# A change to a kernel

A Trainium2 kernel in raw Bass. Each change is traced through the code before it is run; then its result is given, and at the end why.

## The inputs

From the reference program:

~~~python
D_MODEL = 1024
BATCH = 1
SEQ = 512
DEPTH = 1
D_MIX = D_MODEL
D_CONV = D_MIX // 2
CONV_GROUPS = 8
CONV_GROUP_DIM = D_CONV // CONV_GROUPS
CONV_WIDTH = 3
GDN_HEADS = 4
GDN_HEAD_DIM = (D_MIX - D_CONV) // GDN_HEADS
GDN_WIDTH = GDN_HEADS * GDN_HEAD_DIM
GDN_CONV_WIDTH = 4
GDN_CHUNK = 64
D_FF = 2816
NORM_EPS = 1e-6
D_IN_PROJ = 3 * D_CONV + 4 * GDN_WIDTH + 2 * GDN_HEADS
DEPTH_2 = 2
N_A_LAYERS = DEPTH_2 // 2
N_B_LAYERS = DEPTH_2 - N_A_LAYERS
MEM_LEN = 256
MEM_HEADS = 4
MEM_HEAD_DIM = 64
MEM_W = MEM_HEADS * MEM_HEAD_DIM
MIX_W = D_MODEL
MAIN_W = MIX_W - MEM_W
GLA_HEADS = 4
GLA_DV = MAIN_W // GLA_HEADS
GLA_DK = GLA_DV // 2
GLA_RANK = 16
GLA_GATE_NORM = 16.0
GLA_CHUNK = 16
NSA_HEADS = 12
NSA_GROUPS = 4
NSA_HEAD_DIM = MAIN_W // NSA_HEADS
NSA_REP = NSA_HEADS // NSA_GROUPS
CMP_BLOCK = 32
CMP_STRIDE = 16
CMP_HIDDEN = 128
SEL_BLOCK = 64
SEL_TOPK = 16
WINDOW = 512
Q_BLOCK = 64
REL_BUCKETS = 32
REL_MAX_DIST = 128
FFN_DIM = 2816
EPS = 1e-6
def setup_inputs(seed=0):
    out = dict(first_inputs(seed))
    for name, value in second_inputs(seed + 1).items():
        if name != "x":
            out[name + "_2"] = value
    return out
def setup_inputs(seed=0):
    import zlib
    import numpy as np
    out = dict(_drawn_inputs(seed))
    spreads = {}
    factors = {'gdn_A_log': 2.868,
     'gdn_dt_bias': 8.0,
     'gdn_out_norm': 3.243,
     'norm_mix_2': 4.145,
     'norm_mem_2': 8.0,
     'norm_ffn_2': 4.966,
     'conv_b_2': 8.0,
     'gla_b_gate_2': 8.0,
     'gla_out_norm_2': 8.0,
     'kv_norm_2': 8.0,
     'cmp_pos_2': 16.49,
     'cmp_b1_2': 64.0,
     'cmp_b2_2': 200.0,
     'final_norm_2': 22.635,
     'rel_bias_2': 3.527}
    for name, (base, spread) in spreads.items():
        noise = np.random.default_rng([zlib.crc32(name.encode()), seed]).standard_normal(out[name].shape)
        drawn = base * np.exp(spread * noise) if base else spread * noise
        out[name] = jnp.asarray(drawn.astype(out[name].dtype))
    for name, factor in factors.items():
        out[name] = (out[name] * factor).astype(out[name].dtype)
    return out
~~~

## The kernel

This version passes the check below. Parts that the changes do not touch are left out, as marked.

~~~python
import concourse.bass as bass
import numpy as np
from concourse import mybir
from contextlib import ExitStack
ALU = mybir.AluOpType
ACT = mybir.ActivationFunctionType
AX = mybir.AxisListType.X
F32 = mybir.dt.float32
F32R = mybir.dt.float32r
I32 = mybir.dt.int32
P = 128
S = 512
D = 1024
KD = D // P
TT = S // P
# ... lines 16 to 38 left out
class Plan:
    def __init__(self, stages):
        self.order = stages
        self.stages = {s.name: s for s in stages}
# ... lines 43 to 52 left out
            s.before = {t["bank"]: bank_last[t["bank"]] for t in s.tiles if t["bank"] in bank_last}
            for t, tile in enumerate(s.tiles):
                bank_last[tile["bank"]] = (tile["by"], self.evac(s, s.iters - 1, t))
# ... lines 56 to 64 left out
    def ahead(self, s, i, j, by):
# ... lines 66 to 73 left out
        at = max(k for k, (u, _) in enumerate(s.segments) if u == t)
        return CREDIT_PE + s.seg0 + i * len(s.segments) + at + 1
    def used(self, s, i, j):
        at = max(k for k, (_, p) in enumerate(s.segments) if p == j)
# ... lines 78 to 88 left out
    at, first = {}, 0
    for name, n in names:
        at[name] = (first, n)
# ... lines 92 to 96 left out
def build(nc, A, out):
    with ExitStack() as ctx:
        sems = {}
        def sem(name):
            if name not in sems:
                sems[name] = ctx.enter_context(nc.semaphore(name))
            return sems[name]
# ... lines 104 to 113 left out
        ident = sb("ident", [P, P])
# ... lines 115 to 117 left out
        lvl = sb("lvl", [P, 7, P])
# ... lines 119 to 124 left out
        R = 2048
# ... lines 126 to 135 left out
        m_hi = nc.alloc_sbuf_tensor_at("m_hi", [P, 2, S], F32R, offset=at_arena + 4 * (7 * R + R // 2))
        m_lo = nc.alloc_sbuf_tensor_at("m_lo", [P, 2, S], F32R, offset=at_arena + 4 * 7 * R)
        m_hi_f = m_hi[:].bitcast(F32)
        def region(a, n=1):
            return arena[:, a * R:(a + n) * R]
# ... lines 141 to 146 left out
        bank = [ctx.enter_context(nc.psum_tensor(f"bank{b}", [P, S], F32)) for b in range(8)]
        def panel(w, k, c0, cols, step=0, row0=0, nrow=P, first=0, pitch=None, part=0):
            def src(i):
# ... lines 150 to 152 left out
        def features(b, j, cols, at, width=P, k=KD, nk=P, x0=0, by="dve"):
# ... lines 154 to 164 left out
            tiles = [{"bank": m, "rows": P, "cols": S, "token": False, "by": "dve",
                      "terms": [(f, P, m * P, P, f) for f in range(NF)]} for m in range(KD)]
# ... lines 167 to 192 left out
        stages = ffn(0, A["ffn1_w_in"][0], A["ffn1_w_out"][0], 0)
# ... lines 194 to 255 left out
        plan = Plan(stages)
# ... lines 257 to 269 left out
        def load_panels(sp, name, then={}):
            s = plan.stages[name]
            def body(i):
                for j, dmas in enumerate(s.panels):
# ... lines 274 to 279 left out
                    for held, first, shape, src in dmas:
                        k, cols, pitch = shape
                        if pitch:
                            dst = raw[held, s.slot[j], 0:k * pitch].rearrange("p (k n) -> p k n", n=pitch)
                            dst = dst[:, :, first:first + cols]
                        else:
                            dst = raw[held, s.slot[j], first:first + k * cols]
                            dst = dst.rearrange("p (k n) -> p k n", n=cols)
# ... lines 288 to 308 left out
        def split_hi(act, s, i, j):
# ... lines 310 to 314 left out
            hi, _ = split_halves(s, i, j)
# ... lines 316 to 329 left out
        def split_ahead(act, s, i, j):
            if isinstance(i, int) and i == 0 and j == 0 and s.name in SECOND_DONE:
                return
            if not isinstance(i, int):
                split_hi(act, *plan.ahead(s, i, j, 1))
            elif s.panel0 + i * len(s.panels) + j + 1 < plan.panels:
                q = plan.ahead(s, i, j, 1)
                if q[0].split:
                    split_hi(act, *q)
# ... lines 339 to 375 left out
                        if tile["bank"] in s.before:
# ... lines 377 to 380 left out
                    o = bank[tile["bank"]][0:width, :]
# ... lines 382 to 398 left out
                o = bank[tile["bank"]][:]
# ... lines 400 to 403 left out
        def dense_pe(pe, name, between=None, after={}, done=0):
# ... lines 405 to 426 left out
                    acc = bank[tile["bank"]]
                    earlier = [u for u in range(t) if s.tiles[u]["bank"] == tile["bank"]]
                    later = [u for u in range(t, len(s.tiles)) if s.tiles[u]["bank"] == tile["bank"]]
# ... lines 430 to 432 left out
                        if tile["bank"] in s.before:
# ... lines 434 to 480 left out
        def conv_up_act(act, name, evac, between, hook, extra={}):
# ... lines 482 to 500 left out
        def dense_act(act, name, evac, between=None, late=0, hook=None, extra={}):
            s = plan.stages[name]
            def body(i):
                fixed = isinstance(i, int)
                for j in range(len(s.panels)):
                    if s.split:
                        split_ahead(act, s, i, j)
                    wait = late if fixed and i == 0 else 0
                    if wait and j + 1 == wait:
                        hook()
                    for t, tile in enumerate(s.tiles):
                        end = max(term[0] for term in tile["terms"])
                        if end == j and j + 1 >= wait or end < j and j + 1 == wait:
                            evac(act, s, i, t)
                    if fixed and (i, j) in extra:
                        extra[i, j]()
            turns(act, s, body, late > 0, between)
        def conv_up_dve(dve, name, evac, between, hook, extra={}):
# ... lines 519 to 537 left out
        def dense_dve(dve, name, evac, between=None, late=0, hook=None, extra={}, ahead={}):
            s = plan.stages[name]
            def body(i):
                fixed = isinstance(i, int)
                for j in range(len(s.panels)):
                    if s.split:
                        lo_ahead(dve, s, i, j)
                    wait = late if fixed and i == 0 else 0
                    if wait and j + 1 == wait:
                        hook()
                    if fixed and (i, j) in ahead:
                        ahead[i, j]()
                    for t, tile in enumerate(s.tiles):
                        end = max(term[0] for term in tile["terms"])
                        if end == j and j + 1 >= wait or end < j and j + 1 == wait:
                            evac(dve, s, i, t)
                    if fixed and (i, j) in extra:
                        extra[i, j]()
            turns(dve, s, body, late > 0, between)
# ... lines 557 to 566 left out
        def g_split_dve(dve, k, f):
            dve.wait_ge(sem("g_hi"), NF * k + f + 1)
            _, lo, hi = g_home(k)
# ... lines 570 to 578 left out
        def down_dve(dve, k, scale, f_next, beside={}):
# ... lines 580 to 633 left out
        def nothing(eng, s, i, t):
# ... lines 635 to 666 left out
                b = bank[s.tiles[t]["bank"]][:].rearrange("p (o s) -> p o s", o=1)
# ... lines 668 to 680 left out
        def x_lo(dve, f, k):
            dve.wait_ge(sem("x_hi"), xbase(f) + k + 1)
            _, lo, hi = x_home(f)
            nc.vector.scalar_tensor_tensor(out=lo[:, k, :], in0=hT[:, k, :], scalar=gain(f, k), in1=hi[:, k, :],
                                           op0=ALU.mult, op1=ALU.subtract).then_inc(sem("x_ready"), 1)
        def square(act, r, k, ready, scale=1.0):
# ... lines 687 to 746 left out
        def load_sp(sp):
            for name, (first, n) in PAR_AT.items():
                if name == "ffn1_norm":
                    continue
                src = A[name]
# ... lines 752 to 860 left out
            nc.gpsimd.memset(v, 1.0).then_inc(sem("lvl"), 1)
            pool.wait_ge(sem("lvl"), 3 * n + 1)
            nc.gpsimd.affine_select(out=v, in_=v, compare_op=ALU.is_ge, fill=0.0, base=0,
                                    pattern=[[-2 * w, nb], [0, w]], channel_multiplier=1).then_inc(sem("lvl"), 1)
            pool.wait_ge(sem("lvl"), 3 * n + 2)
            nc.gpsimd.affine_select(out=v, in_=v, compare_op=ALU.is_ge, fill=0.0, base=w - 1,
                                    pattern=[[2 * w, nb], [0, w]], channel_multiplier=-1)\
              .then_inc(sem("lvl"), 1)
# ... lines 869 to 882 left out
        def beta_act(act):
            act.wait_ge(*stage_end("mix_ba")[0])
            nc.scalar.activation(ab[:, 0, :], ab[:, 0, :], ACT.Exp, scale=-1.0).then_inc(sem("decay_act"), 1)
# ... lines 886 to 892 left out
        def softplus_act(act):
            act.wait_ge(sem("decay_act"), 3)
            nc.scalar.activation(ab[:, 2, :], ab[:, 2, :], ACT.Exp, scale=-1.0).then_inc(sem("decay_act"), 1)
            act.wait_ge(sem("decay_act"), 4)
            nc.scalar.activation(ab[:, 2, :], ab[:, 2, :], ACT.Ln, bias=1.0).then_inc(sem("decay_act"), 1)
# ... lines 898 to 914 left out
            nc.vector.tensor_tensor(U[:, u, :], bank[s.tiles[t]["bank"]][:], rstd[:], ALU.mult)\
# ... lines 916 to 925 left out
        def squares(act, n, src):
            if n >= 2:
                act.wait_ge(sem("sum_mix"), n - 1)
            nc.scalar.activation(sq[:, n % 2, :], src, ACT.Square).then_inc(sem("sq_mix"), 1)
        def inverse_root(act, n, tile):
            act.wait_ge(sem("norm_mix"), n + 1)
            nc.scalar.activation(tile, tile, ACT.Exp, scale=-0.5).then_inc(sem("inv_mix"), 1)
# ... lines 933 to 935 left out
        def blocks(ap, n=4):
            return ap.rearrange("p (b c) -> p b c", b=n)
        def repeat(ap, n):
            return ap.unsqueeze(1).broadcast_to([P, n, P])
# ... lines 940 to 984 left out
        def columns_act(act):
# ... lines 986 to 990 left out
            nc.scalar.activation(col[:, EG, :], col[:, GC, :], ACT.Exp).then_inc(sem("cols"), 1)
            act.wait_ge(sem("gbc"), 4)
            nc.scalar.activation(col[:, GL, :].rearrange("p (h c) -> p h c", h=4),
                                 H4[:, GBC].rearrange("p h (c s) -> p h c s", s=P)[:, :, :, P - 1],
                                 ACT.Exp).then_inc(sem("cols"), 1)
        def last_column_act(act):
            act.wait_ge(sem("col_dl"), 1)
            nc.scalar.activation(col[:, DL, :], col[:, DL, :], ACT.Exp).then_inc(sem("cols"), 1)
        def decay_act(act):
            act.wait_ge(sem("dec_arg"), 16)
            nc.scalar.activation(B[:, DEC], B[:, DEC], ACT.Exp).then_inc(sem("dec_exp"), 1)
            act.wait_ge(sem("cols"), 4)
            nc.scalar.activation(H4[:, GBC], H4[:, GBC], ACT.Exp).then_inc(sem("gbc_exp"), 1)
# ... lines 1004 to 1149 left out
                nc.vector.tensor_tensor(H4[:, AT, h], bank[4 + h][:], H4[:, DEC, h], ALU.mult).then_inc(sem("at"), 1)
# ... lines 1151 to 1153 left out
        def key_rows_dve(dve, h):
            dve.wait_ge(sem("at"), 4)
# ... lines 1156 to 1158 left out
            for c in range(4):
                b = 4 * h + c
                src = bank[4 + 2 * (h % 2)][:, c * P:(c + 1) * P]
# ... lines 1162 to 1164 left out
        def mix_in_dve(dve):
# ... lines 1166 to 1185 left out
            dense_dve(dve, "mix_in", in_evac_dve, late=2, hook=lambda: (norm_dve(dve, 1), ba_evac_dve(dve)),
                      extra={(0, t): lambda fs=fs: [f() for f in fs] for t, fs in at.items()},
                      ahead={(0, 22): lambda: first_inverse_dve(dve, 2), (0, 23): lambda: key_rows_dve(dve, 1)})
# ... lines 1189 to 1195 left out
        def gdn_dve(dve):
            key_rows_dve(dve, 2)
            key_rows_dve(dve, 3)
            for n in range(1, LEVELS - 1):
                for g in range(4):
                    dve.wait_ge(sem("ty_sum"), 4 * (n - 1) + g + 1)
                    o = B[:, T0, 4 * g:4 * g + 4]
                    nc.vector.tensor_tensor(o, o, blocks(bank[2 + g % 2][:]), ALU.subtract).then_inc(sem("t_new"), 1)
# ... lines 1204 to 1214 left out
            for g in range(4):
                dve.wait_ge(sem("yt_sum"), g + 1)
                o = B[:, T1, 4 * g:4 * g + 4]
                nc.vector.tensor_tensor(o, o, blocks(bank[4 + g % 2][:]), ALU.subtract).then_inc(sem("tt_new"), 1)
# ... lines 1219 to 1222 left out
            def new_values(c):
                u = B[:, UU, c:16:4]
                if c == 0:
                    dve.wait_ge(sem("uw_sum"), 8)
                    dve.wait_ge(sem("uu"), 4)
                    nc.vector.tensor_copy(blocks(VN[:, 0]), u).then_inc(sem("vn"), 1)
# ... lines 1229 to 1274 left out
        def gdn_pool(pool):
# ... lines 1276 to 1279 left out
            for n in range(LEVELS):
# ... lines 1281 to 1285 left out
                for g in range(4):
                    nc.gpsimd.tensor_tensor(B[:, NM + n % 2, 4 * g:4 * g + 4], B[:, NT, 4 * g:4 * g + 4],
                                            repeat(lvl[:, n, :], 4), ALU.mult).then_inc(sem("nm"), 1)
# ... lines 1289 to 1326 left out
            pe.wait_ge(sem("at"), 4)
# ... lines 1328 to 1498 left out
        def mem_load(pool, l, after):
            pool.wait_ge(*after)
# ... lines 1501 to 1522 left out
        def mem_norm_act(act, l):
# ... lines 1524 to 1528 left out
            nc.scalar.activation(mem_rstd, mem_rstd, ACT.Exp, scale=-0.5).then_inc(sem("mem_act"), 1)
# ... lines 1530 to 1534 left out
        def copy_out(eng, by, dst, src, scale=1.0):
            if by == "act":
                nc.scalar.activation(dst, src, ACT.Copy, scale=scale).then_inc(sem("evac_act"), 1)
            else:
                nc.vector.tensor_copy(dst, src).then_inc(sem("evac_dve"), 1)
        def evac_scaled(place, by):
            def evac(dve, s, i, t):
# ... lines 1542 to 1544 left out
                dst, nrow, ncol, scale = place(i, t)
                src, mult = bank[s.tiles[t]["bank"]][0:nrow, 0:ncol], by[0:nrow]
                if len(dst.shape) == 3:
                    src, mult = one(src), one(mult)
                scaled(dst, src, scale, mult).then_inc(sem("evac_dve"), 1)
            return evac
        def evac_packed(heads, by, scale=1.0):
# ... lines 1552 to 1554 left out
                b = bank[s.tiles[t]["bank"]]
# ... lines 1556 to 1558 left out
        def evac_tokens(place, n):
            def evac(act, s, i, t):
                if s.tiles[t]["by"] != "act":
                    return
                if t == 0:
                    act.wait_ge(sem("rcol"), n)
                act.wait_ge(sem("pe_segment"), plan.full(s, i, t))
                dst, nrow, ncol, _ = place(i, t)
                nc.scalar.activation(dst, bank[s.tiles[t]["bank"]][0:nrow, 0:ncol], ACT.Copy,
                                     scale=rcol[:, t % TT:t % TT + 1]).then_inc(sem("evac_act"), 1)
            return evac
        def evac_to(by, place):
            def evac(eng, s, i, t):
# ... lines 1572 to 1574 left out
                dst, nrow, ncol, scale = place(i, t)
                src = bank[s.tiles[t]["bank"]][0:nrow, 0:ncol]
                if len(dst.shape) == 3:
                    src = src.rearrange("p (o s) -> p o s", o=1)
# ... lines 1579 to 1585 left out
        NROUND = 4
        def mem_round_pe(pe, l, r):
# ... lines 1588 to 1603 left out
            if 1 <= r <= NROUND:
# ... lines 1605 to 1608 left out
                for half in range(2):
                    pe.wait_ge(sem("m_scaled"), 4 * n + 2 * half + 2)
                    if n:
                        pe.wait_ge(sem("m_pt"), 2 * (n - 1) + half + 1)
# ... lines 1613 to 1618 left out
            if r >= 2:
# ... lines 1620 to 1622 left out
                pe.wait_ge(sem("m_pt"), 2 * n + 2)
# ... lines 1624 to 1634 left out
                last.then_inc(sem("m_out"), 1)
        def mem_round_act(act, l, r):
            if r < NROUND:
                n = NROUND * l + r
                for half in range(2):
                    act.wait_ge(sem("m_max"), 2 * n + half + 1)
                    if n >= 2:
                        act.wait_ge(sem("m_turned"), 2 * (n - 1))
                    for t in range(2):
                        u = 2 * half + t
                        nc.scalar.activation(mem_p[:, 4 * (r % 2) + u, :], bank[4 + half][:, t * M:(t + 1) * M],
                                             ACT.Exp, bias=mstat[:, r % 2, 0, u:u + 1], scale=0.125,
                                             accum_out=mstat[:, r % 2, 1, u:u + 1]).then_inc(sem("m_exp"), 1)
            if r >= 1:
                q = r - 1
                n = NROUND * l + q
                for half in range(2):
                    act.wait_ge(sem("m_turned"), 2 * n + half + 1)
                    if n >= 2:
                        act.wait_ge(sem("m_out"), n - 1)
                    nc.scalar.activation(mem_pt[:, 2 * (q % 2) + half, :], bank[6 + half][:], ACT.Copy)\
                      .then_inc(sem("m_pt"), 1)
        def mem_out_act(act, l, place):
            for j in range(2):
                act.wait_ge(sem("m_out"), NROUND * l + 2 * j + 2)
                nc.scalar.activation(place[:, j, :], bank[2 + j][:], ACT.Copy).then_inc(sem("x_hi"), 1)
# ... lines 1661 to 1679 left out
        def mem_out_dve(dve, l, base, place, hi):
            dve.wait_ge(sem("m_out"), NROUND * (l + 1))
            for j in range(2):
                dve.wait_ge(sem("x_hi"), base + j + 1)
# ... lines 1684 to 1686 left out
        gate_up = sb("gate_up", [16, 384])
        GDK, GDV, NH = 96, 192, 4
        gq = region(0)[0:GDK].rearrange("p (h s) -> p h s", s=S)
        gk = region(1)[0:GDK].rearrange("p (h s) -> p h s", s=S)
        gg = region(2, 2)[0:96].rearrange("p (t s) -> p t s", s=S)
# ... lines 1692 to 1699 stand in the diff
        A128 = region(8)[:, 0:1024].rearrange("p (b c) -> p b c", c=P)
        go = region(0, 2).rearrange("p (t s) -> p t s", s=S)
        gsq = region(10, 2)[0:96].rearrange("p (t s) -> p t s", s=S)
        tg = region(13)[0:GDK]
        gn = region(9)[0:96].rearrange("p (h s) -> p h s", s=S)
        WIDTHS = [256, 128, 64, 32, 16, 8, 4, 2, 1]
        def v_place(i, t):
            j, tile = divmod(t, TT)
# ... lines 1708 to 1710 left out
        def gate_pe(pe):
            pe.wait_ge(*stage_end("gla_rest")[0])
            pe.wait_ge(sem("gate_landed"), 16 * 7)
            for h in range(NH):
                pe.matmul(bank[4 + h][0:GDK, :], gate_up[:, GDK * h:GDK * (h + 1)], lr, start=True, stop=True)\
                  .then_inc(sem("gate_sum"), 1)
        def gate_in_dve(dve):
            dve.wait_ge(sem("gate_landed"), 16 * 7)
            for h in range(NH):
                dve.wait_ge(sem("gate_sum"), h + 1)
                nc.vector.tensor_scalar(gb[:, h * S:(h + 1) * S], bank[4 + h][0:GDK, :], p96[:, 2 + h:3 + h], None,
                                        ALU.add).then_inc(sem("gate_dve"), 1)
        def gate_log_dve(dve):
            dve.wait_ge(sem("gate_act"), 3)
            nc.vector.scalar_tensor_tensor(out=tg, in0=gb, scalar=0.0, in1=tg, op0=ALU.min, op1=ALU.subtract)\
              .then_inc(sem("gate_dve"), 1)
        def gate_scan_dve(dve, heads):
            dve.wait_ge(sem("gate_dve"), NH + 1)
            for h in heads:
                nc.vector.tensor_tensor_scan(gb[:, h * S:(h + 1) * S],
                                             ones[0:GDK, 0:1].broadcast_to([GDK, S]),
                                             tg[:, h * S:(h + 1) * S], 0.0, ALU.mult, ALU.add)\
                  .then_inc(sem("gate_dve"), 1)
        def gate_abs_act(act):
            act.wait_ge(sem("gate_dve"), NH)
            nc.scalar.activation(tg, gb, ACT.Abs).then_inc(sem("gate_act"), 1)
        def gate_exp_act(act):
            act.wait_ge(sem("gate_act"), 1)
            nc.scalar.activation(tg, tg, ACT.Exp, scale=-1.0).then_inc(sem("gate_act"), 1)
        def gate_ln_act(act):
            act.wait_ge(sem("gate_act"), 2)
            nc.scalar.activation(tg, tg, ACT.Ln, bias=1.0).then_inc(sem("gate_act"), 1)
        def halves(ap, w):
# ... lines 1744 to 1759 stand in the diff
        def first_exp_act(act):
            act.wait_ge(sem("m_turned"), 2 * NROUND)
            for pair in range(2):
                act.wait_ge(sem("gate_dve"), NH + 1 + 2 * (pair + 1))
                heads = slice(2 * pair, 2 * pair + 2)
                middle = gb.rearrange("p (h s) -> p h s", s=S)[:, heads, S // 2 - 1]
                nc.scalar.activation(gref[:, 0, heads], middle, ACT.Copy, scale=-1.0 / 16).then_inc(sem("gate_act"), 1)
                nc.scalar.activation(gref[:, 1, heads], middle, ACT.Copy, scale=1.0 / 16).then_inc(sem("gate_act"), 1)
# ... lines 1768 to 1795 stand in the diff
            if n == 0:
                for h in range(NH):
                    dve.wait_ge(sem("a_sum"), base + h + 1)
                    nc.vector.tensor_copy(A256[:, h], bank[4 + h][:].rearrange("p (k s) -> p k s", k=2))\
                      .then_inc(sem("a_out"), 1)
            elif n == 1:
# ... lines 1802 to 1850 stand in the diff
            x = region(2 + half)[0:96]
            nc.scalar.activation(x, x, ACT.Silu).then_inc(sem("gg_silu"), 1)
        def go_squares_act(act):
            act.wait_ge(sem("lvl_w"), 2 * len(WIDTHS))
            act.wait_ge(sem("a_sum"), a_before(len(LEVEL_ORDER)))
# ... lines 1856 to 1858 left out
        def go_roots_act(act):
            for h in range(NH):
                act.wait_ge(sem("sum_mix"), 16 + h + 1)
                nc.scalar.activation(gn[:, h, :], bank[4 + h][0:96, :], ACT.Ln, bias=eps[0:96], scale=1.0 / GDV)\
                  .then_inc(sem("norm_mix"), 1)
            for h in range(NH):
                inverse_root(act, 16 + h, gn[:, h, :])
        def go_pe(pe, t):
            h, d = divmod(t, 2)
            if t == 0:
                pe.wait_ge(sem("a_out"), a_before(len(LEVEL_ORDER)))
                wait_all(pe, stage_end("gla_g") + stage_end("gla_v"))
# ... lines 1871 to 1893 left out
        def go_out_dve(dve):
            dve.wait_ge(sem("a_sum"), a_before(len(LEVEL_ORDER)))
# ... lines 1896 to 1993 left out
        pos = region(5)[0:32, 1024:1152].rearrange("p (j d) -> p j d", j=2)
# ... lines 1995 to 2004 left out
        w1 = [region(9, 2).rearrange("p (q n) -> p q n", n=P), region(7, 2).rearrange("p (q n) -> p q n", n=P)]
# ... lines 2006 to 2040 left out
        def rel_sp(sp):
            sp.wait_ge(*stage_end("ffn2_down")[0])
            sp.dma_start(tbl, A["rel_bias_2"]).then_inc(sem("nsa_small"), 16)
            for j in range(2):
                sp.dma_start(pos[:, j, :], A["cmp_pos_2"][j]).then_inc(sem("nsa_small"), 16)
# ... lines 2046 to 2067 left out
        def table_pool(pool):
            for p in range(NPAIR):
# ... lines 2070 to 2072 left out
                elif p == 1:
                    pool.wait_ge(sem("rel_rest"), 32 * (NPAIR - 1))
                    pool.wait_ge(sem("m_out"), 2 * NROUND)
# ... lines 2076 to 2150 left out
        def cmp_act(act, j):
            for half in range(2):
                act.wait_ge(sem("c_pe"), 2 * j + half + 1)
                nc.scalar.activation(hid[:, j, half:4:2, :], bank[4 + 2 * j + half][:, 0:2 * NCMP]
                                     .rearrange("p (g n) -> p g n", n=NCMP), ACT.Silu,
                                     bias=column("cmp_b1_2", j)).then_inc(sem("c_hid"), 1)
# ... lines 2157 to 2329 left out
        def exp_act(act, m, between=None):
# ... lines 2331 to 2333 left out
            if t is None:
                nc.scalar.activation(pb[:, 0:8 * NCMP], pb[:, 0:8 * NCMP], ACT.Exp).then_inc(sem("n_exp"), 1)
# ... lines 2336 to 2421 left out
        def result_act(act):
            act.wait_ge(sem("sq_summed"), 9)
            nc.scalar.activation(rcol[:], bank[0][:, 0:TT], ACT.Ln, bias=eps[:], scale=1.0 / D).then_inc(sem("rms"), 1)
            act.wait_ge(sem("rms"), 17)
            nc.scalar.activation(rcol[:], rcol[:], ACT.Exp, scale=-0.5).then_inc(sem("rms"), 1)
# ... lines 2427 to 2452 left out
        def result_sp(sp):
# ... lines 2454 to 2458 left out
            sp.wait_ge(sem("stored"), 16 * TT)
# ... lines 2460 to 2470 left out
        def _(sp):
# ... lines 2472 to 2485 left out
        def _(pool):
# ... lines 2487 to 2498 left out
            nc.gpsimd.memset(AD[:], 0.0).then_inc(sem("ad_zero"), 1)
# ... lines 2500 to 2532 left out
        def _(act):
# ... lines 2534 to 2546 left out
            dense_act(act, "ffn1_up", up_evac_act, lambda: (mem_norm_act(act, 0), g_first_act(act, 1)),
                      late=4, hook=lambda: rstd_act(act, 2))
# ... lines 2549 to 2556 left out
            dense_act(act, "mem0_kv", evac_to("act", mem_place))
            dense_act(act, "gla_rest", nothing,
                      extra={(0, 0): lambda: final_squares(3, 6),
                             (0, 1): lambda: (final_squares(6, KD), rstd_act(act, 3)), (0, 2): lambda: rstd2_act(act)})
            dense_act(act, "gla_q", nothing,
                      extra={(0, 1): lambda: gate_abs_act(act),
                             (0, 2): lambda: (gate_exp_act(act), mem_round_act(act, 0, 0))})
# ... lines 2564 to 2577 stand in the diff
                      extra={(0, 0): lambda: (go_squares_act(act), go_roots_act(act)),
                             **{(0, u + 1): lambda u=u: [go_hi_act(act, 3 * u + r) for r in range(3)] for u in range(2)}})
            split_second(act, "ffn2_up")
            fill_act(act, 6, 5, h_from("gla_out"))
            conv_up_act(act, "ffn2_up", conv_evac_act, lambda: (mem_norm_act(act, 1), g_first_act(act, 2)),
# ... lines 2583 to 2587 left out
            dense_act(act, "mem1_kv", evac_to("act", mem_place))
            dense_act(act, "kv_f", nothing, extra={(0, 1): lambda: rstd_act(act, 6)})
            dense_act(act, "kv_t", evac_tokens(kvt_place, 2), extra={(0, 3): lambda: cmp_act(act, 0)})
# ... lines 2591 to 2593 left out
            dense_act(act, "nsa_g", nothing, extra={(0, 0): lambda: cmp_act(act, 1)})
# ... lines 2595 to 2612 left out
        def _(dve):
# ... lines 2614 to 2617 left out
            dense_dve(dve, "mix_ba", nothing)
# ... lines 2619 to 2622 left out
            dense_dve(dve, "ffn1_up", up_evac_dve, lambda: g_first_dve(dve, 1), late=4, hook=lambda: norm_dve(dve, 2),
# ... lines 2624 to 2626 left out
            dense_dve(dve, "mem0_kv", evac_to("dve", mem_place))
            dense_dve(dve, "gla_rest", evac_scaled(rest_place, rstd2), late=3, hook=lambda: rstd2_end_dve(dve),
                      extra={(0, 1): lambda: rstd2_dve(dve)})
            dense_dve(dve, "gla_q", evac_packed(gq, rstd2, GDK ** -0.5),
                      extra={(0, 0): lambda: (rcol_dve(dve, bank[3], 1), gate_in_dve(dve)),
                             (0, 1): lambda: mem_round_dve(dve, 0, 0), (0, 2): lambda: mem_round_dve(dve, 0, 1)})
            dense_dve(dve, "gla_k", evac_packed(gk, rstd2),
# ... lines 2634 to 2661 stand in the diff
                             (0, 1): lambda: [go_lo_dve(dve, f) for f in range(3)],
                             (0, 2): lambda: [go_norm_dve(dve, t) for t in range(4, 8)],
                             (0, 3): lambda: [go_lo_dve(dve, f) for f in range(3, 6)],
                             (0, 4): lambda: final_dve(dve, 0, 3), (0, 5): lambda: final_dve(dve, 3, 6),
                             (0, 6): lambda: final_dve(dve, 6, KD)})
# ... lines 2667 to 2673 left out
            dense_dve(dve, "mem1_kv", evac_to("dve", mem_place))
            dense_dve(dve, "kv_f", evac_scaled(kv_place, rstd[:]), late=2, hook=lambda: norm_dve(dve, 6),
                      extra={(0, 5): lambda: small_dve(dve), (0, 6): lambda: pos_dve(dve, 0)})
            dense_dve(dve, "kv_t", nothing, extra={(0, 0): lambda: (rcol_dve(dve, bank[7], 2), pos_dve(dve, 1)),
# ... lines 2678 to 2693 left out
        def _(pe):
            load_pe(pe)
            dense_pe(pe, "ffn0_up", after={1: lambda: params_pe(pe), 2: lambda: norm_pe(pe, 0)})
# ... lines 2697 to 2701 left out
            dense_pe(pe, "ffn1_up", lambda: mem_sum_pe(pe, 0),
                     after={2: lambda: (pe.wait_ge(sem("mem_dve"), 4), norm_pe(pe, 2))})
            down_pe(pe, 1)
            dense_pe(pe, "mem0_kv")
            dense_pe(pe, "gla_rest", after={0: lambda: norm_pe(pe, 3), 1: lambda: norm_pe(pe, 4)})
            dense_pe(pe, "gla_q", after={0: lambda: (rcol_pe(pe, rstd2, bank[3], stage_end("gla_rest")), gate_pe(pe)),
                                         1: lambda: (wait_all(pe, stage_end("mem0_kv")), pe.wait_ge(sem("gate_dve"), NH),
# ... lines 2709 to 2718 stand in the diff
            dense_pe(pe, "ffn2_up", lambda: mem_sum_pe(pe, 1), done=2,
                     after={0: lambda: (wait_all(pe, stage_end("gla_out")), mem_turn_pe(pe, 1)),
                            2: lambda: (pe.wait_ge(sem("mem_dve"), 17), norm_pe(pe, 5))})
            down_pe(pe, 2)
            dense_pe(pe, "mem1_kv")
            dense_pe(pe, "kv_f", after={0: lambda: norm_pe(pe, 6), 4: lambda: rel_pe(pe)})
            rcol_pe(pe, rstd[:], bank[7], [(sem("rms"), 14)])
            dense_pe(pe, "kv_t", after={t: lambda t=t: cmp_pe(pe, t) for t in range(8)})
            dense_pe(pe, "nsa_g", after={0: lambda: cmp_end_pe(pe, 0), 1: lambda: cmp_end_pe(pe, 1), 2: lambda: gates_pe(pe)})
            dense_pe(pe, "nsa_q", after={r: lambda r=r: mem_round_pe(pe, 1, r) for r in range(NROUND + 2)})
            attend_pe(pe)
            heads_first_pe(pe)
            dense_pe(pe, "nsa_out", done=1)
            dense_pe(pe, "ffn3_up", after={2: lambda: norm_pe(pe, 7)})
# ... lines 2733 to 2749 left out
~~~

## The check

Each version is built for the chip and then run in the instruction-level simulator with its race detector on. The run must end, and the outputs must be finite and agree with the reference within bounds. A version can fail by a data race, a semaphore race, a deadlock, NaN or inf, wrong values, a read of memory that it has not written, or a refusal by the build. The simulator fills memory that was never written with NaN and refuses most reads of bytes that still belong to an earlier tile.

## Change 1, to the kernel above

~~~diff
--- before.py
+++ after.py
@@ -1692,8 +1692,7 @@
         gv = region(4, 2)[:, 0:3072].rearrange("p (t c) -> p t c", c=768)
         lr = region(5)[0:16, 1024:1536]
         gb = region(9)[0:GDK]
-        gx = region(10)[0:GDK]
-        gw = region(11)[0:GDK]
+        gx0 = region(10)[0:GDK]
         gl2 = region(12)[0:GDK]
         AD = region(12).rearrange("p (b c) -> p b c", c=P)
         A256 = region(13).rearrange("p (h k s) -> p h k s", h=NH, k=2)
@@ -1744,16 +1743,23 @@
             v = ap.rearrange("p (b h r) -> p b h r", h=2, r=w)
             return v[:, :, 0, :], v[:, :, 1, :]
         LEVEL_ORDER = [9] + list(range(9))
-        A_COUNT = [2 if n == 1 else NH for n in LEVEL_ORDER]
+        A_COUNT = [2, NH, 2] + [1] * 7
+        def gx(n):
+            return gx0 if n % 2 == 0 else region(2 if n == 1 else 6)[0:GDK]
+        def gw(n):
+            return region(3 if n % 2 == 0 and n < 8 else 11)[0:GDK]
+        def level_bank(n):
+            return 4 + n % 4
         def a_before(pos):
             return sum(A_COUNT[:pos])
         def level_sub_dve(dve, n):
             w = WIDTHS[n]
             nb = NH * S // (2 * w)
             b0, b1 = halves(gb, w)
-            x0, x1 = halves(gx, w)
+            x0, x1 = halves(gx(n), w)
             ref = b0[:, :, w - 1:w].broadcast_to([GDK, nb, w])
-            dve.wait_ge(sem("lvl_w"), 2 * n)
+            if n >= 2:
+                dve.wait_ge(sem("lvl_w"), 2 * (n - 1))
             nc.vector.tensor_tensor(x1, b1, ref, ALU.subtract).then_inc(sem("lvl_x"), 1)
             nc.vector.tensor_tensor(x0, ref, b0, ALU.subtract).then_inc(sem("lvl_x"), 1)
         gref = sb("gref", [96, 2, 4])
@@ -1768,28 +1774,34 @@
                 act.wait_ge(sem("gate_act"), 3 + 2 * pair + 2)
                 for h in range(2 * pair, 2 * pair + 2):
                     early, late = slice(h * S, h * S + S // 2), slice(h * S + S // 2, (h + 1) * S)
-                    nc.scalar.activation(gx[:, late], gb[:, late], ACT.Exp, bias=gref[:, 0, h:h + 1], scale=1.0 / 16)
-                    last = nc.scalar.activation(gx[:, early], gb[:, early], ACT.Exp, bias=gref[:, 1, h:h + 1],
+                    nc.scalar.activation(gx0[:, late], gb[:, late], ACT.Exp, bias=gref[:, 0, h:h + 1], scale=1.0 / 16)
+                    last = nc.scalar.activation(gx0[:, early], gb[:, early], ACT.Exp, bias=gref[:, 1, h:h + 1],
                                                 scale=-1.0 / 16)
             last.then_inc(sem("lvl_exp"), 1)
         def level_exp_act(act, n):
             act.wait_ge(sem("lvl_x"), 2 * n)
-            nc.scalar.activation(gx, gx, ACT.Exp, scale=1.0 / 16).then_inc(sem("lvl_exp"), 1)
+            nc.scalar.activation(gx(n), gx(n), ACT.Exp, scale=1.0 / 16).then_inc(sem("lvl_exp"), 1)
         def level_mul_dve(dve, n):
             w = WIDTHS[n]
-            _, x1 = halves(gx, w)
-            x0, _ = halves(gx, w)
+            x0, x1 = halves(gx(n), w)
             dve.wait_ge(sem("lvl_exp"), n + 1)
-            if n:
+            if n == 8:
                 dve.wait_ge(sem("a_sum"), a_before(n + 1))
+            elif n >= 2:
+                dve.wait_ge(sem("a_sum"), a_before(n))
+            elif n:
+                dve.wait_ge(sem("m_out"), NROUND)
             else:
                 wait_all(dve, stage_end("gla_k"))
-                dve.wait_ge(sem("m_out"), NROUND)
             q1 = halves(region(0)[0:GDK], w)[1]
             k0 = halves(region(1)[0:GDK], w)[0]
-            w0, w1 = halves(gw, w)
+            w0, w1 = halves(gw(n), w)
             nc.vector.tensor_tensor(w1, q1, x1, ALU.mult).then_inc(sem("lvl_w"), 1)
             nc.vector.tensor_tensor(w0, k0, x0, ALU.mult).then_inc(sem("lvl_w"), 1)
+        def half_rows(e):
+            return slice(64 * e, 64 * e + 64)
+        def late(ap, w):
+            return ap.rearrange("p (b h r) -> p b h r", h=2, r=w)[:, :, 1, :]
         def take_dve(dve, pos):
             n = LEVEL_ORDER[pos]
             base = a_before(pos)
@@ -1802,49 +1814,112 @@
                 for g in range(2):
                     dve.wait_ge(sem("a_sum"), base + g + 1)
                     nc.vector.tensor_copy(A128[:, 4 * g:4 * g + 4], blocks(bank[4 + g][:])).then_inc(sem("a_out"), 1)
+            elif n == 2:
+                dve.wait_ge(sem("a_sum"), base + 1)
+                for odd in range(2):
+                    last = nc.vector.tensor_copy(AD[0:64, odd:16:2, 64:P],
+                                                 bank[level_bank(n)][half_rows(odd), :].rearrange("p (t c) -> p t c", c=64))
+                last.then_inc(sem("a_out"), 1)
+            elif n < len(WIDTHS):
+                dve.wait_ge(sem("a_sum"), base + 1)
+                w = WIDTHS[n]
+                for e in range(2):
+                    f = half_rows(e)
+                    mask = late(lvl[f, 8 - n, f], w).bitcast(mybir.dt.uint32)
+                    dst = AD[f, :, f].rearrange("p t (b h r) -> p t b h r", h=2, r=w)[:, :, :, 1, :]
+                    last = nc.vector.copy_predicated(dst, mask.unsqueeze(1).broadcast_to([64, 16, 32 // w, w]),
+                                                     bank[level_bank(n)][f, :].rearrange("p (t b r) -> p t b r", t=16, r=w))
+                last.then_inc(sem("a_out"), 1)
             else:
-                mask = lvl[:, 8 - n, :] if n < len(WIDTHS) else ident[:]
-                for h in range(NH):
-                    dve.wait_ge(sem("a_sum"), base + h + 1)
-                    if pos == 0:
-                        dve.wait_ge(sem("ad_zero"), 1)
-                    else:
-                        dve.wait_ge(sem("a_out"), a_before(0 if n == 2 else pos - 1) + h + 1)
-                    nc.vector.copy_predicated(AD[:, 4 * h:4 * h + 4], repeat(mask.bitcast(mybir.dt.uint32), 4),
-                                              blocks(bank[4 + h][:])).then_inc(sem("a_out"), 1)
-        def level_free_pe(pe, pos, h):
-            if pos:
-                pe.wait_ge(sem("a_out"), a_before(pos - 1) + min(h + 1, A_COUNT[pos - 1]))
+                dve.wait_ge(sem("ad_zero"), 1)
+                for g in range(2):
+                    dve.wait_ge(sem("a_sum"), base + g + 1)
+                    for e in range(2):
+                        f = half_rows(e)
+                        mask = ident[f, f].bitcast(mybir.dt.uint32).unsqueeze(1).broadcast_to([64, 8, 64])
+                        last = nc.vector.copy_predicated(AD[f, 8 * g:8 * g + 8, f], mask,
+                                                         bank[4 + g][f, :].rearrange("p (t c) -> p t c", c=64))
+                    last.then_inc(sem("a_out"), 1)
+        def bank_free_pe(pe, n, g):
+            if n == 0 and g < 2:
+                pe.wait_ge(sem("a_out"), g + 1)
+            elif n == 1:
+                pe.wait_ge(sem("a_out"), a_before(1) + g + 1)
+            elif n in (2, 3):
+                pe.wait_ge(sem("a_out"), a_before(1) + n + 1)
+            elif n in (4, 5):
+                pe.wait_ge(sem("a_out"), a_before(2) + n - 3)
+            elif n >= 6:
+                pe.wait_ge(sem("a_out"), a_before(n - 3) + 1)
         def level_pe(pe, pos):
             n = LEVEL_ORDER[pos]
-            src = gw.rearrange("p (h s) -> p h s", s=S)
-            if n < len(WIDTHS):
-                pe.wait_ge(sem("lvl_w"), 2 * n + 2)
-            else:
+            if n == len(WIDTHS):
                 wait_all(pe, stage_end("gla_k"))
                 pe.wait_ge(sem("m_exp"), 4 * NROUND)
-                pe.wait_ge(sem("m_pt"), 2 * NROUND)
-            if n == 1:
                 for g in range(2):
-                    level_free_pe(pe, pos, g)
-                    for u in range(4):
-                        h, k = 2 * g + u // 2, 2 * (u % 2)
-                        last = pe.matmul(bank[4 + g][:, u * P:(u + 1) * P], src[:, h, k * P:(k + 1) * P],
-                                         src[:, h, (k + 1) * P:(k + 2) * P], start=True, stop=True)
+                    for b in range(8 * g, 8 * g + 8):
+                        for e in range(2):
+                            x = slice(b * P + 64 * e, b * P + 64 * e + 64)
+                            at = slice(64 * (b % 8), 64 * (b % 8) + 64)
+                            last = pe.matmul(bank[4 + g][half_rows(e), at], region(1)[0:GDK, x], region(0)[0:GDK, x],
+                                             start=True, stop=True)
                     last.then_inc(sem("a_sum"), 1)
                 return
-            for h in range(NH):
-                level_free_pe(pe, pos, h)
-                if n == 0:
+            w, src = WIDTHS[n], gw(n)
+            pe.wait_ge(sem("lvl_w"), 2 * n + 2)
+            if n == 0:
+                for h in range(NH):
+                    bank_free_pe(pe, n, h)
                     for k in range(2):
-                        last = pe.matmul(bank[4 + h][:, 256 * k:256 * k + 256], src[:, h, k * P:(k + 1) * P],
-                                         src[:, h, 256:512], start=True, stop=True)
-                else:
-                    for t in range(TT):
-                        x = slice(t * P, (t + 1) * P)
-                        a, c = (src[:, h, x], src[:, h, x]) if n < len(WIDTHS) else (gk[:, h, x], gq[:, h, x])
-                        last = pe.matmul(bank[4 + h][:, x], a, c, start=True, stop=True)
+                        last = pe.matmul(bank[4 + h][:, 256 * k:256 * k + 256], src[:, h * S + k * P:h * S + (k + 1) * P],
+                                         src[:, h * S + 256:(h + 1) * S], start=True, stop=True)
+                    last.then_inc(sem("a_sum"), 1)
+            elif n == 1:
+                for g in range(2):
+                    bank_free_pe(pe, n, g)
+                    for u in range(4):
+                        b = 8 * g + 2 * u
+                        last = pe.matmul(bank[4 + g][:, u * P:(u + 1) * P], src[:, b * P:(b + 1) * P],
+                                         src[:, (b + 1) * P:(b + 2) * P], start=True, stop=True)
+                    last.then_inc(sem("a_sum"), 1)
+            elif n == 2:
+                bank_free_pe(pe, n, 0)
+                for b in range(16):
+                    at = slice(64 * (b // 2), 64 * (b // 2) + 64)
+                    last = pe.matmul(bank[level_bank(n)][half_rows(b % 2), at], src[:, b * P:b * P + 64],
+                                     src[:, b * P + 64:(b + 1) * P], start=True, stop=True)
                 last.then_inc(sem("a_sum"), 1)
+            else:
+                bank_free_pe(pe, n, 0)
+                for b in range(16):
+                    for e in range(2):
+                        x = slice(b * P + 64 * e, b * P + 64 * e + 64)
+                        last = pe.matmul(bank[level_bank(n)][half_rows(e), 32 * b:32 * b + 32], src[:, x],
+                                         late(src[:, x], w), start=True, stop=True)
+                last.then_inc(sem("a_sum"), 1)
+        def take_value_act(act, t):
+            evac_tokens(v_place, 1)(act, plan.stages["gla_v"], 0, t)
+        def values_act(act):
+            s = plan.stages["gla_v"]
+            split_ahead(act, s, 0, 0)
+            mem_round_act(act, 0, 4)
+            first_exp_act(act)
+            level_exp_act(act, 1)
+            mem_out_act(act, 0, m_hi)
+            take_value_act(act, 0)
+            level_exp_act(act, 2)
+            for j in range(3):
+                if j:
+                    level_exp_act(act, 2 * j + 1)
+                    take_value_act(act, 4 * j)
+                take_value_act(act, 4 * j + 1)
+                if j:
+                    level_exp_act(act, 2 * j + 2)
+                take_value_act(act, 4 * j + 2)
+                split_ahead(act, s, 0, 2 * j + 1)
+                if j < 2:
+                    split_ahead(act, s, 0, 2 * j + 2)
+                    take_value_act(act, 4 * j + 3)
         def gg_act(act, half):
             s = plan.stages["gla_g"]
             act.wait_ge(sem("evac_dve"), plan.evac(s, 0, 3 * half + 2))
@@ -2564,14 +2639,10 @@
             dense_act(act, "gla_k", nothing,
                       extra={(0, 0): lambda: (mem_round_act(act, 0, 1), gate_ln_act(act)),
                              (0, 1): lambda: mem_round_act(act, 0, 2), (0, 2): lambda: mem_round_act(act, 0, 3)})
-            dense_act(act, "gla_v", evac_tokens(v_place, 1),
-                      extra={(0, 0): lambda: (mem_round_act(act, 0, 4), first_exp_act(act), mem_out_act(act, 0, m_hi),
-                                              level_exp_act(act, 1), level_exp_act(act, 2)),
-                             **{(0, 2 * j): lambda j=j: (level_exp_act(act, 2 * j + 1), level_exp_act(act, 2 * j + 2))
-                                for j in (1, 2)}})
+            values_act(act)
             dense_act(act, "gla_g", nothing,
-                      extra={(0, 0): lambda: level_exp_act(act, 7), (0, 1): lambda: level_exp_act(act, 8),
-                             (0, 4): lambda: gg_act(act, 0)})
+                      extra={(0, 0): lambda: (take_value_act(act, 11), level_exp_act(act, 7)),
+                             (0, 1): lambda: level_exp_act(act, 8), (0, 4): lambda: gg_act(act, 0)})
             gg_act(act, 1)
             functions_act(act, LN_EXP)
             dense_act(act, "gla_out", nothing,
@@ -2634,28 +2705,30 @@
                       extra={(0, 0): lambda: (mem_round_dve(dve, 0, 2), gate_log_dve(dve)),
                              (0, 1): lambda: (mem_round_dve(dve, 0, 3), gate_scan_dve(dve, (0, 1))),
                              (0, 2): lambda: gate_scan_dve(dve, (2, 3))})
-            def level(n):
-                level_mul_dve(dve, n)
-                level_sub_dve(dve, n + 1)
-                take_dve(dve, n)
             def first_levels():
+                level_sub_dve(dve, 1)
                 level_mul_dve(dve, 0)
+                level_sub_dve(dve, 2)
                 take_dve(dve, 0)
                 mem_out_dve(dve, 0, xbase(5), m_lo, m_hi_f)
-                level_sub_dve(dve, 1)
-                level(1)
-            def seventh_level():
-                level_mul_dve(dve, 6)
-                take_dve(dve, 6)
-                level_sub_dve(dve, 7)
-            dense_dve(dve, "gla_v", nothing,
-                      extra={(0, 0): first_levels, (0, 2): lambda: (level(2), level(3)),
-                             (0, 4): lambda: (level(4), level(5)), (0, 5): seventh_level})
+                level_mul_dve(dve, 1)
+                take_dve(dve, 1)
+            def two_levels(n):
+                level_sub_dve(dve, n + 1)
+                if n > 2:
+                    take_dve(dve, n - 1)
+                level_mul_dve(dve, n)
+                level_sub_dve(dve, n + 2)
+                take_dve(dve, n)
+                level_mul_dve(dve, n + 1)
+            dense_dve(dve, "gla_v", nothing, extra={(0, 0): first_levels, (0, 2): lambda: two_levels(2),
+                                                    (0, 4): lambda: two_levels(4)})
             dense_dve(dve, "gla_g", evac_packed(gg, rstd2),
-                      extra={(0, 0): lambda: level_mul_dve(dve, 7), (0, 1): lambda: level_sub_dve(dve, 8),
-                             (0, 2): lambda: level_mul_dve(dve, 8)},
-                      ahead={(0, 1): lambda: take_dve(dve, 7), (0, 3): lambda: take_dve(dve, 8),
-                             (0, 4): lambda: take_dve(dve, 9)})
+                      extra={(0, 0): lambda: (take_dve(dve, 5), take_dve(dve, 6), level_sub_dve(dve, 8)),
+                             (0, 1): lambda: take_dve(dve, 7), (0, 3): lambda: take_dve(dve, 8)},
+                      ahead={(0, 0): lambda: (level_mul_dve(dve, 6), level_sub_dve(dve, 7)),
+                             (0, 1): lambda: level_mul_dve(dve, 7), (0, 2): lambda: level_mul_dve(dve, 8),
+                             (0, 5): lambda: take_dve(dve, 9)})
             go_out_dve(dve)
             dense_dve(dve, "gla_out", nothing,
                       extra={(0, 0): lambda: [go_norm_dve(dve, t) for t in range(4)],
@@ -2709,10 +2782,11 @@
                                                      mem_round_pe(pe, 0, 0)),
                                          2: lambda: mem_round_pe(pe, 0, 1)})
             dense_pe(pe, "gla_k", after={r: lambda r=r: mem_round_pe(pe, 0, 2 + r) for r in range(3)})
-            dense_pe(pe, "gla_v", after={0: lambda: (mem_round_pe(pe, 0, 5), level_pe(pe, 0)),
+            level_pe(pe, 0)
+            dense_pe(pe, "gla_v", after={0: lambda: mem_round_pe(pe, 0, 5),
                                          1: lambda: (level_pe(pe, 1), pe.wait_ge(sem("x_ready"), xbase(5) + 2)),
                                          **{2 * n + 1: lambda n=n: level_pe(pe, n + 1) for n in range(1, 6)}})
-            dense_pe(pe, "gla_g", after={0: lambda: level_pe(pe, 7), 2: lambda: level_pe(pe, 8), 3: lambda: level_pe(pe, 9)})
+            dense_pe(pe, "gla_g", after={0: lambda: level_pe(pe, 7), 1: lambda: level_pe(pe, 8), 3: lambda: level_pe(pe, 9)})
             gla_main_pe(pe)
             gla_out_pe(pe)
             pair_pe(pe, (plan.stages["ffn2_up"], 0), (plan.stages["ffn2_up"], 1))
~~~

### Trace

1. Hunks in order.
 - Names: `gx`/`gw` become functions. `gx0` is region 10, `gx(1)` region 2, other odd `gx` region 6. `gw` is region 3 for even n below 8, else region 11.
 - Counts: `A_COUNT` becomes [2, 4, 2, 1, 1, 1, 1, 1, 1, 1], and `level_bank` is 4 + n % 4.
 - `level_sub_dve`: the wait on `lvl_w` is now only for n >= 2.
 - `first_exp_act`, `level_exp_act`, `level_mul_dve`: new buffers and new waits on `a_sum` and `m_out`.
 - `take_dve`: compact copies from half-bank rows; the waits on `a_out` go.
 - `bank_free_pe`, `level_pe`: 64-row matmuls and new bank waits; the `m_pt` wait goes.
 - `values_act`: the ACT order for `gla_v` is written out.
 - Schedules on DVE, ACT and PE are moved; `level_sub_dve(dve, 1)` becomes the first item of `first_levels`.

2. Counts. Position 0 is level 9 and position p is level p-1. `a_before` gives 0, 2, 6, 8, 9, 10, 11, 12, 13, 14, 15. PE increments twice for level 9, four times for 0, twice for 1, once for the rest. `take_dve` increments equally: two for `g`, four, two, then one `last`. The counts agree.

3. Banks. Level 9 now uses banks 4 and 5, last read by the memory Exp; `m_exp` at `4 * NROUND` covers them. Does dropping `m_pt` expose banks 6 and 7? Their first new writer is level 0, heads 2 and 3, on PE after `mem_round_pe(pe, 0, 5)`, which waits `m_pt` at `2 * n + 2`. It closes.
 Levels 2 and 3 (banks 6, 7) wait `a_out` 5 and 6, level 0's third and fourth takes. Levels 4 and 5 wait 7 and 8, level 1's takes. Level 6 waits 9 (level 2), level 7 waits 10 (level 3), level 8 waits 11 (level 4, also bank 4). All match.

4. `gw` reuse. Level 2 writes region 3 after `a_sum` 6, so PE has read level 0. Level 3 writes region 11 after 8, so level 1 is read. Level 8 writes region 11 over level 7 and waits `a_before(9)` = 14, which includes level 7. Level 6 reads region 3 while `gla_g` will fill `gg` there. `gg_act` shows region 2 complete at tile 2; `take_dve(dve, 7)` at panel 1 waits for level 6's `a_sum`. If one tile ends per panel, region 3 is free in time; the stage table is left out.

5. `gx` reuse. Sub 3 rewrites region 6, first used there after `mem_out_dve` waited `m_out`. Sub 2 waits `lvl_w` 2, set by mul 0, the last reader of region 10. Sub n waits 2(n-1), which is mul n-2 done. The destinations hold.

6. The other operand of the subtraction is `gb`. Who orders it for sub 1? Writer: `gate_scan_dve`, `nc.vector.tensor_tensor_scan(gb[:, h * S:(h + 1) * S], ...).then_inc(sem("gate_dve"), 1)`, heads 2 and 3 in `gla_k`'s extra (0, 2). Reader: `nc.vector.tensor_tensor(x1, b1, ref, ALU.subtract)` in `level_sub_dve(dve, 1)`, now first in `gla_v`'s extra (0, 0). With n = 1 the function waits on nothing.
 Before the change, sub 1 waited `lvl_w` 2, set after mul 0, which waited `lvl_exp` 1, which ACT set after `gate_dve` reached 9 (NH + 1 + 4). That chain proved all four scans done. Moving sub 1 ahead of mul 0 removes it.

7. Does queue order suffice? The Trainium skill's VectorE page says the drain does not make a same-engine read-after-write safe, and that a semaphore is needed (one intervening op also removed the stale read on the chip). The only work that can stand between is `lo_ahead` for `gla_v` panel 0. Its body is left out. Its partner is ACT's `split_ahead(act, s, 0, 0)`, issued in `values_act` before `first_exp_act`, so before ACT's waits on `gate_dve` 7 and 9. ACT's earlier `mem_round_act(act, 0, 3)` needs `m_max` from DVE work issued before these scans. PE's `stage_end("gla_k")` covers evacuations that precede extra (0, 2). No printed line carries the completion of heads 2 and 3 to sub 1. The kernel elsewhere does wait in this very situation: `gate_scan_dve` waits `gate_dve` NH + 1 for the DVE's own `tg`. This access is unordered.

8. `take_dve` without `a_out` waits. Position 5 (level 4, w = 16) writes columns 16-31 and 48-63 of each half; position 6 (level 5, w = 8) writes 8-15, 24-31 and so on. Columns 24-31 overlap, and the two takes run back to back in `gla_g`'s extra (0, 0). The second waits only `a_sum` of level 5, which follows mul 5, issued before position 5's take. `bank_free_pe` for level 5 asks only `a_out` 8. So two predicated writes to the same AD columns have no semaphore between them either. The masks select different elements, so values need not suffer.

9. Values. Level 2's 64 x 64 blocks go to `AD[0:64, odd:16:2, 64:P]`, matching `half_rows(b % 2)` and slot b // 2. For levels 3 to 8, 32 columns hold the late columns of one 64-block, and the destination view selects the same late columns. Level 9 puts diagonal 64-blocks in half rows at 64 * (b % 8). They agree. Output partitions start at 0 or 64, which are legal column tiles.

10. Deadlock. Mul 0 needs `first_exp_act`, which needs `m_turned` from `gla_k`'s rounds. Level 1 needs exp 2, issued after value tile 0, which PE finishes before it. Split 1 and split 2 follow value tile 2, which PE reaches after level 0. If segments run two tiles per panel as the `after` keys suggest, exp 3 follows tile 3, exp 4 tile 5, exp 6 tile 9, each before the level that needs it. No cycle appears.

11. Weighing. Banks, counts, indices and progress hold. The read of `gb` by the hoisted sub 1 has lost its only wait, and it comes first, on every schedule; the overlapping AD takes are a second unordered pair later. The forecast is a data race on `gb`; the remaining doubt is whether the unseen `lo_ahead` or the detector's treatment of one engine's own order covers it.

Verdict before the run: it fails with a data race (chance of passing: 23 in 100).

### Result

The version failed with a data race.

~~~text
RaceCondition: Single-core race (core 0)
READ(arena_49) without proper synchronization with prior op WRITE(arena_49) which is DVE instruction #745, but this READ is only synchronized with DVE instructions through #740.
Prior Instruction I-4982 : DVE TensorScalarPtr wait:S[gate_dve]>=5 out=[dt.float32@arena_49_set+18432:[[28672, 96], [1, 512]]] in=[dt.float32@ones_set:[[128, 96], [0, 512]], 0, dt.float32@arena_49_set+26624:[[28672, 96], [1, 512]]] op0=AluOpType.mult reverse0=False op1=AluOpType.add reverse1=False apply_transpose=False is_tensor_scalar_addr=False is_scalar_tensor_tensor=True is_tensor_tensor_scan=True negate_second_output=False  update:S[gate_dve]++1
Current Instruction I-4994 : DVE TensorTensor out=[dt.float32@arena_49_set+4224:[[28672, 96], [256, 8], [1, 128]]] in=[dt.float32@arena_49_set+18560:[[28672, 96], [256, 8], [1, 128]], dt.float32@arena_49_set+18559:[[28672, 96], [256, 8], [0, 128]]] op=AluOpType.subtract  update:S[lvl_x]++1
~~~

## Trying a fix

Steps 6 and 7 found this: the prior write, DVE #745, is a `gb` scan; the current read is the hoisted sub 1, synchronized only through #740. Sub 1 needs `gate_dve` at 2 * NH + 1. The overlapping AD takes of step 8 get an `a_out` wait.

~~~diff
--- before.py
+++ after.py
@@ -1761,4 +1761,6 @@
             if n >= 2:
                 dve.wait_ge(sem("lvl_w"), 2 * (n - 1))
+            else:
+                dve.wait_ge(sem("gate_dve"), 2 * NH + 1)
             nc.vector.tensor_tensor(x1, b1, ref, ALU.subtract).then_inc(sem("lvl_x"), 1)
             nc.vector.tensor_tensor(x0, ref, b0, ALU.subtract).then_inc(sem("lvl_x"), 1)
@@ -1822,4 +1824,5 @@
                 last.then_inc(sem("a_out"), 1)
             elif n < len(WIDTHS):
+                dve.wait_ge(sem("a_out"), base)
                 dve.wait_ge(sem("a_sum"), base + 1)
                 w = WIDTHS[n]
~~~

`gate_dve` reaches 9 from four additions, one log step and four scans, all issued earlier on DVE, so the wait closes the read of `gb` without a cycle. The `a_out` wait counts only earlier takes, which run in position order, so it cannot block either. The remaining risk is a hidden fault: an earlier user of regions 2, 3 or 6 in left-out lines, or the timing of `gla_g` tiles into region 3. Chance of passing: 80 in 100.

The patched version passed the check.

The pass shows the race on `gb` gone; the patched version was not run on a chip. The patch cures the fault and keeps the hoist of sub 1, which now waits for all four scans. No run tested the `gate_dve` wait without the `a_out` hunk, so that hunk is not proven needed. At position 4 it gives order that the bytes do not ask for: level 2's block shares none with level 3's columns.

## Why change 1 failed

The deciding rule comes from the message and the Trainium skill's VectorE page: same-engine issue order does not make a read-after-write safe. Before the change `lvl_w` at 2 protected the read, through mul 0 and ACT's wait on the scans. That page measured one intervening Vector instruction as enough. Head 0 has the other scans between; what follows head 3's scan is left out, so harm on a chip is unclear, not run.

The trace in hindsight. Steps 6 and 7 decided it, on the pair the message names. They stress heads 2 and 3, while the message reports head 0's scan; heads 0 and 1 were uncovered as well.

Step 10 is false in "Level 1 needs exp 2, issued after value tile 0": mul 1 waits for `lvl_exp` at 2, met by `first_exp_act` and `level_exp_act(act, 1)`, which is issued before `take_value_act(act, 0)`.

The failing run settles the doubt in step 11 about the unseen `lo_ahead` and the detector. It did not reach step 8's unordered AD takes. The patched version orders them with `dve.wait_ge(sem("a_out"), base)`, so no run shows whether they would have been reported. Steps 4, 7 and 10 leaned on left-out lines.

To carry over. To carry over: when a Vector instruction is hoisted ahead of the one whose wait chain covered its inputs, list every operand, not only the rewritten buffer, and find the semaphore wait, direct or through a chain, or the explicit drain that proves each earlier writer complete, and for the rewritten buffer each earlier reader too, those on the same engine included.
